# A change to a kernel

A Trainium2 kernel in raw Bass. Each change is traced through the code before it is run; then its result is given, and at the end why.

## The inputs

From the reference program:

~~~python
D_MODEL = 1024
BATCH = 1
SEQ = 512
DEPTH = 2
GRID_W = 64
CTX_LEN = 256
HEAD_DIM = 64
MIX_HALF = D_MODEL // 2
N_MOD = 9
D_FF = ((8 * D_MODEL // 3 + 127) // 128) * 128
EPS = 1e-6
ROPE_THETA = 10000.0
NEG = -1e30
N_EVEN = (DEPTH + 1) // 2
N_ODD = DEPTH // 2
A_HEADS = MIX_HALF // HEAD_DIM
A_KV_HEADS = A_HEADS // 4
WINDOW = 128
A_BLOCK = 128
A_W = A_HEADS * HEAD_DIM
A_KV = A_KV_HEADS * HEAD_DIM
B_GROUPS = MIX_HALF // HEAD_DIM
B_CHUNK = 128
B_W = B_GROUPS * HEAD_DIM
EVEN_SPLIT = [A_W, A_W + A_KV, A_W + 2 * A_KV, A_W + 2 * A_KV + B_W]
EVEN_IN = A_W + 2 * A_KV + 2 * B_W
EVEN_MIX = A_W + B_W
POOL_WINDOWS = (2, 4, 8, 16)
C_GROUPS = len(POOL_WINDOWS)
C_W = MIX_HALF
C_GROUP_W = C_W // C_GROUPS
D_HEADS = MIX_HALF // HEAD_DIM
D_W = D_HEADS * HEAD_DIM
NA_ROWS = 8
NA_COLS = 16
ODD_SPLIT = [C_W, C_W + D_W, C_W + 2 * D_W]
ODD_IN = C_W + 3 * D_W
ODD_MIX = C_W + D_W
DEPTH_2 = 1
HEAD_DIM_2 = 128
DN_HEADS = D_MODEL // 256
CONV_WIDTH = 4
CHUNK = 64
def setup_inputs(seed=0):
    out = dict(first_inputs(seed))
    for name, value in second_inputs(seed + 1).items():
        if name != "x":
            out[name + "_2"] = value
    return out
def setup_inputs(seed=0):
    import zlib
    import numpy as np
    out = dict(_drawn_inputs(seed))
    spreads = {}
    factors = {'ctx': 2.836,
     'a_q_gain': 8.0,
     'a_k_gain': 8.0,
     'a_sink': 8.0,
     'b_v_gain': 7.67,
     'b_bias': 3.44,
     'c_scale': 2.851,
     'd_q_gain': 8.0,
     'd_k_gain': 8.0,
     'd_rpb': 8.0,
     'norm_w_2': 5.685,
     'dn_dt_bias_2': 8.0,
     'dn_norm_w_2': 8.0,
     'q_norm_w_2': 8.0,
     'k_norm_w_2': 8.0}
    for name, (base, spread) in spreads.items():
        noise = np.random.default_rng([zlib.crc32(name.encode()), seed]).standard_normal(out[name].shape)
        drawn = base * np.exp(spread * noise) if base else spread * noise
        out[name] = jnp.asarray(drawn.astype(out[name].dtype))
    for name, factor in factors.items():
        out[name] = (out[name] * factor).astype(out[name].dtype)
    return out
~~~

## The kernel

This version passes the check below. Parts that the changes do not touch are left out, as marked.

~~~python
import concourse.bass as bass
from concourse import mybir
import math
import numpy as np
from contextlib import ExitStack
P = 128
D = 1024
KD = D // P
TX, TC = 512, 256
T = TX + TC
TZ = T + 2
ZROW = T + 64
# ... lines 13 to 24 left out
UNIT = WMAX // 2
UNITS = 7
HF = TX - P
# ... lines 28 to 44 left out
        self.name, self.tiles, self.chunks, self.mode = name, tiles, chunks, mode
# ... lines 46 to 62 left out
        self.first = k == 0 and stage.name.endswith("up0")
        self.made = (3, 4, 2) if k == 1 and stage.name.endswith("up0") else (0, 1, 2)
        self.order = (0, 1, 2, 3, 4, 6, 5) if self.first else tuple(range(UNITS))
def plan():
    stages = []
    for f in range(4):
        for i, (_, pairs) in enumerate(PARTS[f]):
# ... lines 70 to 79 left out
    second = [Stage("dn_in", 12, KD, "x"), Stage("dn_z", 4, KD, "x"), Stage("gates_dn", 8, KD, "x")]
# ... lines 81 to 86 left out
def stream(stages):
    ada = Stage("ada", ADA_START, 2, "own_x")
    tiles, mods = [], {}
# ... lines 90 to 101 left out
    for _ in range(ADA_START):
# ... lines 103 to 113 left out
def build(nc, t):
    f32, f32r = mybir.dt.float32, mybir.dt.float32r
    ALU, ACT, AX = mybir.AluOpType, mybir.ActivationFunctionType, mybir.AxisListType
    STAGES = plan()
    ST = {s.name: s for s in STAGES}
    TILES, ADA, MODS = stream(STAGES)
    PROD, NTILES = TILES[ADA_START:], len(TILES)
    ctx = ExitStack()
    with ctx:
        place = {"at": (nc.sbuf_base + 63) // 64 * 64}
# ... lines 124 to 127 left out
        def sb(name, at, shape, dt=f32):
            return nc.alloc_sbuf_tensor_at(name, [P] + list(shape), dt, offset=at)
# ... lines 130 to 136 left out
        FM_AT = region(words(5, UNIT))
        R_SIZE = 24 * words(T)
        R_AT = region(R_SIZE)
        SCR_AT = region(words(4, T))
# ... lines 141 to 153 left out
        ident = small("ident", [P])
# ... lines 155 to 162 left out
        ZQ_AT = region(words(4, P))
# ... lines 164 to 169 left out
        nmx = small("nmx", [4])
# ... lines 171 to 176 left out
        psum = ctx.enter_context(nc.psum_tensor("psum", [P, 4096], f32))
# ... lines 178 to 196 left out
        assert behind_last + words(D + ROW) <= hid_at and behind + words(D + ROW) <= R_AT + words(23, T)
        assert ZL_AT == ZH_AT + words(KD, ZROW)
        fgate = sb("fgate", SCR_AT, [2, FW])
        fup = sb("fup", SCR_AT + words(2, ROW), [2, FW])
        assert 4 * ROW <= 3 * T
        s_u = sb("s_u", SCR_AT + words(3, T), [FW])
        xin = sb("xin", ZH_AT, [6, D])
        adaw = sb("adaw", R_AT, [12, 1024])
        xsq = sb("xsq", SCR_AT, [2, D])
        rf = sb("rf", R_AT + words(23, T), [T])
        ev = sb("ev", R_AT, [15, T])
        e2 = R_AT + words(15, T)
# ... lines 209 to 214 left out
        assert e3 + words(6, 512) <= R_AT + words(23, T)
        epart = sb("epart", e3 + words(2, TX), [TX])
        esq = sb("esq", e3 + words(3, TX), [2, T])
# ... lines 218 to 227 stand in the diff
        er = sb("er", SCR_AT + words(4, 640) + words(3, P), [108])
        nsinks = sb("nsinks", SCR_AT + words(4, 640) + words(3, P) + words(112), [8])
        assert 4 * 640 + 3 * P + 120 <= 4 * T
        ox = sb("ox", R_AT, [8, TX])
        okv = sb("okv", R_AT + words(8, TX), [8, T])
        pcnt = sb("pcnt", R_AT + words(8, TX) + words(5, T), [4, TX])
        o2 = R_AT + words(8, TX) + words(8, T)
# ... lines 235 to 245 left out
        assert o3 + words(3, PADP) + words(4, P) + words(80) <= R_AT + words(23, T)
        assert 2 * 512 <= 3 * PADP
        od_s = sb("od_s", SCR_AT, [3, 512])
        osq = sb("osq", SCR_AT + words(2, T), [2, T])
        DW = TX + 4
        dn = sb("dn", R_AT, [12, DW])
# ... lines 252 to 298 left out
        def S(name):
            if name not in made:
                made[name] = ctx.enter_context(nc.semaphore(name))
            return made[name]
        raw_loaded = [S(f"raw_loaded{c}") if c % 2 == 0 else S(f"ada_loaded{c}") for c in range(2 * NRAW)]
        w_hi, w_lo, tile_done, drained = S("w_hi"), S("w_lo"), S("tile_done"), S("drained")
# ... lines 305 to 314 left out
        DUOS = []
        READS, COPIES = [0], [0]
        for tile in PROD:
            if isinstance(tile, Pair):
# ... lines 319 to 322 left out
                tile.waits = [[] for _ in range(UNITS)]
                if tile.first:
                    tile.banks, tile.sums_free = {0: 4, 1: 3, 2: 2, 3: 5, 4: 6, 6: 7, 5: 4}, banks.pop(0)
                    assert banks.pop(1) == tile.sums_free
                    tile.waits[5].append((snapped, copied + 1))
                    free = {2: (f_read, read + 1), 3: (f_read, read + 2), 5: (f_read, read + 3), 6: (f_read, read + 5),
                            7: (f_read, read + 6), 4: (f_gate, 3 * s + 2)}
                else:
                    a, b, c = (2, 3, 1) if odd else (4, 5, 0)
                    tile.banks = {0: a, 1: b, 2: a, 3: b, 4: a, 6: a, 5: c}
                    for step, sem, count in ((2, snapped, copied + 1), (3, snapped, copied + 2), (4, snapped, copied + 3),
                                             (6, f_read, read + 2)):
                        tile.waits[step].append((sem, count))
                    free = {a: (f_read, read + 4), b: (f_read, read + 1), c: (f_read, read + 3)}
                for step, bank in sorted(tile.banks.items()):
                    if bank in banks:
                        tile.waits[step].append(banks.pop(bank))
# ... lines 340 to 358 left out
            if tile.n in DR:
                last_in[slot] = (drained, DR[tile.n])
# ... lines 361 to 374 left out
        class Load:
# ... lines 376 to 383 left out
            def lo(self, a=0, b=None):
# ... lines 385 to 414 left out
        SPLITS, OWN, SUMS_AT = {}, {}, {}
# ... lines 416 to 430 left out
        for at in [(PROD[0].n, 0), (PROD[1].n, 0)]:
# ... lines 432 to 453 left out
        for n, beside in MODS.items():
# ... lines 455 to 461 left out
        def all_drained(stage):
            return DR[stage.n[-1]]
# ... lines 464 to 556 left out
        def chunk_products(stage, n, q, xh, xl):
            at = TILES[n].slot * stage.pitch
            hi, lo = hi_of(n), lo_of(n)
# ... lines 560 to 596 left out
        def act_tiles(act, stage, use=None):
# ... lines 598 to 742 left out
        EVEN, ODD, GROUPS = (5, UNITS + 1), (0, 3), ((5, 7), (2, 5), (0, 2))
# ... lines 744 to 749 left out
        def z_forms(act, k, c):
            raw_form, scale = forms(c // 2)[0], norm_scale(k)
            first, second = (EVEN, ODD)[c % 2]
# ... lines 753 to 756 left out
        def z_shifts(pool, k, c):
            layer, kind = NORM_SHIFT[k]
            raw_form = forms(c // 2)[0]
            first, second = (EVEN, ODD)[c % 2]
# ... lines 761 to 840 left out
        def norm_logs(act, k):
            act.wait_ge(n_sum, k + 1)
            at = norm_first(k)
            nc.scalar.activation(rf[:, at:T], psum[:, NPS[k] + at:NPS[k] + T], ACT.Ln,
                                 bias=eps_c[:, 0:1], scale=1.0 / D).then_inc(n_sd, 1)
# ... lines 846 to 855 left out
        def beside(pe, k, q):
# ... lines 857 to 876 left out
        def norm_act(act, k, tokens, scale, bias):
            act.wait_ge(n_sum, k + 1)
            nc.scalar.activation(ncol[:, 0:tokens // P], psum[:, NSUM:NSUM + tokens // P], ACT.Sqrt,
                                 bias=eps_c[:, 0:1], scale=1.0 / D).then_inc(n_sd, 1)
            act.wait_ge(mod_done, MOD_OF_NORM[k])
            for c in range(KD):
                act.wait_ge(n_t, c + 1)
                nc.scalar.activation(scr[:, c % 2, 0:tokens], scr[:, c % 2, 0:tokens], ACT.Identity,
                                     bias=bias(c, 0), scale=scale(c, 0)).then_inc(n_zf, 1)
# ... lines 886 to 963 left out
        def formed_act(act, f, up, pairs):
            for k, n in enumerate(up.n):
# ... lines 966 to 999 left out
                nc.scalar.activation(fgate[:, 1, 0:HF], fgate[:, 1, 0:HF], ACT.Silu,
                                     bias=fgate[:, 1, HF:HF + 1]).then_inc(f_silu, 1)
# ... lines 1002 to 1006 left out
                nc.scalar.activation(fgate[:, 0, TC:HF], fgate[:, 0, TC:HF], ACT.Silu,
                                     bias=fgate[:, 0, HF:HF + 1]).then_inc(silu_done, 1)
# ... lines 1009 to 1017 left out
        def formed_dve(dve, f, up, pairs):
            late = []
            for k, n in enumerate(up.n):
# ... lines 1021 to 1056 left out
                else:
                    own = [4, 5, 6] if OWN[n] or before.first else [2, 3, 4, 5, 6]
# ... lines 1059 to 1171 left out
        def ffn_act(act, f):
# ... lines 1173 to 1175 left out
            for up, down, pairs in ffn_parts(f):
                def silu(n, j):
# ... lines 1178 to 1186 left out
                    else:
                        act.wait_ge(gate_scaled, pairs + j // 2 + 1)
                        for g, _, _, a in up.parts:
                            part = to[:, a:a + (TX, TC)[g]]
                            last = nc.scalar.activation(part, part, ACT.Silu,
                                                        bias=gshift[:, j // 2 % 2, g:g + 1])
# ... lines 1193 to 1254 left out
        def link(eng, name, ins):
            chain[name] = chain.get(name, 0) + 1
            ins.then_inc(S(name + "_chain"), 1)
            eng.wait_ge(S(name + "_chain"), chain[name])
# ... lines 1259 to 1490 left out
        def head_roots(act, gr):
            act.wait_ge(hn_mm, gr.items[-1].k + 1)
            nc.scalar.activation(gr.rr[:, 0, 0:gr.total], psum[:, gr.sums:gr.sums + gr.total], ACT.Sqrt,
                                 bias=eps_c[:, 0:1], scale=gr.mean).then_inc(hn_sd, 1)
# ... lines 1495 to 1524 left out
        at_qk, at_s, at_e, at_p, at_t, at_pc, at_pv, at_o = [S("att_" + x) for x in
            ("scores", "scores_read", "exp", "probs", "transposed", "probs_t", "pv", "out")]
        O0, PT0 = 3072, 2048
        class Unit:
            def __init__(self, keys, segs, vals, out, s, pt):
                self.keys, self.segs, self.vals, self.out, self.s, self.pt = keys, segs, vals, out, s, pt
            def scores(self, c, w):
                return psum[:, 1024 + c:1024 + c + w]
            def probs(self, c, w):
                return self.s[:, self.i % 2, c:c + w]
# ... lines 1535 to 1545 left out
        def att_pe(pe, name, fill):
            us = units[name]
            for i in range(len(us) + 2):
                if i < len(us):
                    u = us[i]
                    if i >= 1:
                        pe.wait_ge(at_s, u.u)
                    for q, k, c, w in u.keys:
                        last = nc.tensor.matmul(u.scores(c, w), q, k, start=True, stop=True)
                    last.then_inc(at_qk, 1)
                if 1 <= i < len(us) + 1:
                    u = us[i - 1]
                    pe.wait_ge(at_p, u.u + 1)
                    if u.i >= 1:
                        pe.wait_ge(at_pc, u.u)
# ... lines 1561 to 1563 left out
                    last.then_inc(at_t, 1)
                if i > 1:
                    u = us[i - 2]
                    pe.wait_ge(at_pc, u.u + 1)
                    if u.i >= 1:
                        pe.wait_ge(at_o, u.u)
# ... lines 1570 to 1572 left out
                    last.then_inc(at_pv, 1)
                fill(att_fills(name)[i])
        def att_act(act, name, fill):
            us = units[name]
            for i in range(len(us) + 2):
                if 1 <= i < len(us) + 1:
                    u = us[i - 1]
                    act.wait_ge(at_t, u.u + 1)
                    if u.i >= 2:
                        act.wait_ge(at_pv, u.u - 1)
                    nc.scalar.activation(u.pt[:, u.u % 2, 0:len(u.vals) * P],
                                         psum[:, PT0:PT0 + len(u.vals) * P], ACT.Copy).then_inc(at_pc, 1)
                if i < len(us):
                    u = us[i]
                    w, k = len(u.vals) * P, u.u % 4
                    act.wait_ge(at_s, u.u + 1)
                    nc.scalar.activation(u.probs(0, w), u.probs(0, w), ACT.Exp, bias=nmx[:, k:k + 1],
                                         accum_out=rsum[:, k:k + 1]).then_inc(at_e, 1)
                fill(att_fills(name)[i])
        def att_dve(dve, name, fill, settle):
            us = units[name]
            def scale_scores(u):
                w, k = len(u.vals) * P, u.u % 4
                dve.wait_ge(at_qk, u.u + 1)
                if u.i > 1:
                    dve.wait_ge(at_t, u.u - 1)
# ... lines 1599 to 1602 left out
                link(dve, "dve", nc.vector.reduce_max(nmx[:, k:k + 1], u.probs(0, w), AX.X))
                nc.vector.tensor_scalar(nmx[:, k:k + 1], nmx[:, k:k + 1], -1.0, None, ALU.mult).then_inc(at_s, 1)
            def divide(u):
                w, k = len(u.vals) * P, u.u % 4
                dve.wait_ge(at_e, u.u + 1)
                link(dve, "dve", nc.vector.reciprocal(rinv[:, k:k + 1], rsum[:, k:k + 1]))
                nc.vector.tensor_scalar(u.probs(0, w), u.probs(0, w), rinv[:, k:k + 1], None,
                                        ALU.mult).then_inc(at_p, 1)
            for i in range(len(us) + 2):
# ... lines 1612 to 1615 left out
                if i < len(us):
                    divide(us[i])
                if i > 1:
                    u = us[i - 2]
                    dve.wait_ge(at_pv, u.u + 1)
                    nc.vector.tensor_copy(u.out, u.output()).then_inc(at_o, 1)
        ev_loaded, ev_mask_in = consts, S("masks_loaded")
        EV_IN = 16 * len(const_loads) + 48
        EQ, EU, EO = ST["ev_qkv"], ST["ev_uv"], ST["ev_out"]
        e_sq, e_sum, e_root, e_r, e_spr, e_kn, e_rot, e_part, e_rope = [S("ev_" + x) for x in
            ("sq", "sum", "root", "r", "spread", "k_normed", "rotated", "rot_parts", "roped")]
# ... lines 1627 to 1638 stand in the diff
            def __init__(self, *stages):
                self.units = [(s, k, q) for s in stages for k in range(s.tiles) for q in range(s.chunks)]
                self.at, self.late = 0, []
# ... lines 1642 to 1652 left out
        def even_pool(pool):
            pool.wait_ge(tile_done, done(EQ.n[0] - 1))
            pool.dma_start(ropea[:], t["c_ropea"]).then_inc(ev_loaded, 16)
            pool.dma_start(wst[:], t["wst"]).then_inc(ev_loaded, 16)
# ... lines 1657 to 1702 stand in the diff
        DRAIN, CUBE, TANH, GELU = at(-3, 0), at(-2, 1), at(-2, 2), at(-1, 3)
        VV_SQUARE, VV_GAIN, VV_SUM = [{i: k for i, k in x.items() if k < 4} for x in (at(-1, 3), at(0, 4), at(1, 5))]
        VV_ROOT = 15
        VV_STEPS = {16 + a: a for a in range(6)}
        MIX_STEPS = {34 + s: s for s in range(12)}
        CAT_ROWS = [QROW, QROW + 1, QROW + 2, UROW, UROW + 1, UROW + 2, UROW + 3, QROW + 3]
# ... lines 1709 to 1715 stand in the diff
                last = token_sums(c, sq[:, a * P:(a + 1) * P], pick)
            last.then_inc(sem, 1)
        def qk_sums(pe, i):
            pe.wait_ge(e_sq, i + 1)
            if i:
                pe.wait_ge(e_root, i)
            if i < 2:
                item_sums(pe, KROW + i, 6 * i, sel64[:, 18:19], e_sum, esq[:, i % 2])
# ... lines 1724 to 1730 left out
        def qk_square(act, i):
            row = KROW + i if i < 2 else QROW + i - 2
            act.wait_ge(drained, DR[EQ.n[row]])
            if i >= 2:
                act.wait_ge(e_sum, i - 1)
            nc.scalar.activation(esq[:, i % 2], ev[:, row, :], ACT.Square).then_inc(e_sq, 1)
        def qk_root(act, i):
            act.wait_ge(e_sum, i + 1)
            if i < 2:
                nc.scalar.activation(er[:, 6 * i:6 * i + 6], psum[:, E_SUM + 6 * i:E_SUM + 6 * i + 6], ACT.Sqrt,
                                     bias=eps_c[:, 0:1], scale=1.0 / 64).then_inc(e_root, 1)
            else:
                c = 12 * i - 12
                nc.scalar.activation(er[:, c:c + 12], psum[:, E_SUM + c:E_SUM + c + 12], ACT.Sqrt,
                                     bias=eps_c[:, 2:3], scale=1.0).then_inc(e_root, 1)
# ... lines 1746 to 1753 left out
        def k_spread(pe, i):
            pe.wait_ge(e_r, i + 1)
            if i:
                pe.wait_ge(e_kn, i)
# ... lines 1758 to 1762 left out
        def k_norm(dve, i):
            dve.wait_ge(e_spr, i + 1)
            nc.vector.scalar_tensor_tensor(ev[:, KROW + i, :], ev[:, KROW + i, :], cols[:, AK:AK + 1],
                                           psum[:, E_SPR:E_SPR + T], ALU.mult, ALU.mult).then_inc(e_kn, 1)
        ROTATIONS = [QROW, KROW, KROW + 1, QROW + 1, QROW + 2, QROW + 3]
        def rotate(pe, j):
            row = ROTATIONS[j]
            if row < 2:
                pe.wait_ge(e_kn, row + 1)
            else:
                pe.wait_ge(drained, DR[EQ.n[row]])
# ... lines 1774 to 1779 left out
        def rope(dve, j):
# ... lines 1781 to 1784 left out
            if j:
                dve.wait_ge(e_rope, j)
            nc.vector.tensor_tensor(epart[:], psum[:, E_ROT:E_ROT + TX], sin, ALU.mult).then_inc(e_part, 1)
# ... lines 1788 to 1794 left out
            nc.vector.tensor_tensor(x, x, epart[:], ALU.add).then_inc(e_rope, 1)
        def chunks_pe(pe, run, count):
            for s, k, q in run.take(count, True):
                n = s.n[k]
                if q == 0:
                    weights_ready(pe, n)
                last = chunk_products(s, n, q, zh, zl)
                if q == s.chunks - 1:
                    last.then_inc(tile_done, 1)
        def beside_act(act, run, i, count):
            row = lambda k: ev[:, VVROW + k, :]
            if i in DRAIN:
                k = DRAIN[i]
                act.wait_ge(drained, DR[EU.n[k]])
                if k:
                    act.wait_ge(g_done, k)
                else:
                    act.wait_ge(v_tr, 1)
                nc.scalar.activation(gpart[:], row(k), ACT.Square).then_inc(g_sq, 1)
            if i in TANH:
                k = TANH[i]
                act.wait_ge(g_cube, k + 1)
                nc.scalar.activation(gpart[:], gpart[:], ACT.Tanh, scale=GELU_CUBE * GELU_IN).then_inc(g_tanh, 1)
            for s, k, q in run.take(count, True):
                if q == 0:
                    hi_beside(act, s.n[k])
            if i in VV_SQUARE:
                k = VV_SQUARE[i]
                act.wait_ge(g_done, k + 1)
                if k >= 2:
                    act.wait_ge(v_sum, k - 1)
                nc.scalar.activation(esq[:, k % 2], row(k), ACT.Square, scale=0.5).then_inc(v_sq, 1)
            if i in VV_GAIN:
                k = VV_GAIN[i]
                nc.scalar.activation(row(k), row(k), ACT.Copy, scale=cols[:, BV + k:BV + k + 1]).then_inc(v_gained, 1)
            if i == VV_ROOT:
                act.wait_ge(v_sum, 4)
                nc.scalar.activation(vr[:], psum[:, E_SUM + 64:E_SUM + 112], ACT.Sqrt,
                                     bias=eps_c[:, 0:1], scale=1.0 / 64).then_inc(e_root, 1)
        def beside_dve(dve, run, i, count):
            row = lambda k: ev[:, VVROW + k, :]
            if i in DRAIN:
                k = DRAIN[i]
                drain_row(dve, EU, EU.n[k], ev[:, VVROW + k])
            if i in GELU:
                k = GELU[i]
                dve.wait_ge(g_tanh, k + 1)
                nc.vector.scalar_tensor_tensor(row(k), gpart[:], 1.0, row(k), ALU.add, ALU.mult).then_inc(g_done, 1)
            if i in CUBE:
                k = CUBE[i]
                dve.wait_ge(g_sq, k + 1)
                nc.vector.scalar_tensor_tensor(gpart[:], gpart[:], 1.0 / GELU_CUBE, row(k),
                                               ALU.add, ALU.mult).then_inc(g_cube, 1)
            for s, k, q in run.take(count, True):
                if q == 0:
                    lo_beside(dve, s.n[k])
            if i == VV_ROOT + 1:
                dve.wait_ge(e_root, 7)
                link(dve, "dve", nc.vector.reciprocal(vr[:], vr[:]))
                nc.vector.tensor_scalar(vr[:], vr[:], 0.5, None, ALU.mult).then_inc(e_r, 1)
# ... lines 1855 to 1863 left out
        def vv_rows_dve(dve, a):
            dve.wait_ge(e_r, 7)
            dve.wait_ge(vv_tr, a + 1)
            by_head = lambda ap: ap.rearrange("p (m h d) -> p m h d", m=4, h=2)
            r = vr[:].rearrange("p (m a h) -> p a m h", m=4, a=6)[:, a]
            nc.vector.tensor_tensor(by_head(vvt[:, a, :]), by_head(psum[:, E_MIX:E_MIX + 512]),
                                    r.unsqueeze(3).to_broadcast([P, 4, 2, 64]), ALU.mult).then_inc(vv_cp, 1)
# ... lines 1871 to 1883 left out
        def mix_dve(dve, s):
            a, first = s % 6, s // 6 * 2
            mix = psum[:, E_MIX:E_MIX + 256].rearrange("p (m n) -> p m n", m=2)
            dve.wait_ge(mx_mm, s + 1)
            link(dve, "dve", nc.vector.tensor_tensor(mb[:], mix, bbias[:, first:first + 2], ALU.add))
            u = ev[:, UROW + first:UROW + first + 2, a * P:(a + 1) * P]
            nc.vector.scalar_tensor_tensor(u, mb[:], 0.5, u, ALU.mult, ALU.mult).then_inc(mx_d, 1)
        CAT_PARTS = ((0, TX, TC), (TX, T, 0))
        def cat_hi(act, j):
            c, row = CAT_CHUNKS[j], CAT_ROWS[j]
            if row >= UROW:
                act.wait_ge(mx_d, 6 if c < 2 else 12)
            else:
                act.wait_ge(at_o, 12 * (c - 4) + 12)
            for s, e, to in CAT_PARTS:
                last = nc.scalar.activation(zh[:, c, to:to + e - s], ev[:, row, s:e], ACT.Copy)
            last.then_inc(ev_cat_hi, 1)
        def cat_lo(dve, j):
            c, row = CAT_CHUNKS[j], CAT_ROWS[j]
            dve.wait_ge(ev_cat_hi, j + 1)
            for s, e, to in CAT_PARTS:
                last = nc.vector.tensor_tensor(zl[:, c, to:to + e - s], ev[:, row, s:e],
                                               zh[:, c, to:to + e - s], ALU.subtract)
            last.then_inc(ev_cat_lo, 1)
        def even_pe(pe):
# ... lines 1909 to 1919 left out
            run = Along(EU)
            for turn in range(EV_TURNS):
                if turn == 0:
# ... lines 1923 to 1925 left out
                if turn == 1:
                    pe.wait_ge(e_kn, 2)
                    for a in range(6):
                        last = nc.tensor.transpose(psum[:, E_VT + a * P:E_VT + (a + 1) * P],
                                                   ev[:, VROW, a * P:(a + 1) * P], ident[:])
# ... lines 1931 to 1933 left out
                if turn == 2:
                    rotate(pe, 3)
                    qk_sums(pe, 5)
                if turn == 3:
                    rotate(pe, 4)
                if turn == 4:
# ... lines 1940 to 2005 stand in the diff
        def even_act(act):
            def along(n, k):
                if k == 0:
# ... lines 2009 to 2014 left out
            act_tiles(act, EQ, along)
            run = Along(EU)
            for turn in range(EV_TURNS):
# ... lines 2018 to 2058 stand in the diff
            def along(n, k):
                if k == 2:
                    dve.wait_ge(n_r, 2)
                    nc.vector.tensor_scalar(permqe[:], perm_a[:], cols[:, AQ:AQ + 1], None, ALU.mult).then_inc(e_perm, 1)
# ... lines 2063 to 2070 left out
            drain_to(dve, EQ, ev, norm=1, then=along)
            run = Along(EU)
            for turn in range(EV_TURNS):
                if turn == 0:
                    k_norm(dve, 1)
                rope(dve, turn + 1)
                if turn == 1:
                    dve.wait_ge(v_tr, 1)
                    for d in range(2):
                        last = nc.vector.tensor_copy(vdup[:, :, :, d, :], psum[:, E_VT:E_VT + T]
                                                     .rearrange("p (a g d) -> p a g d", a=6, g=2))
                    last.then_inc(v_cp, 1)
# ... lines 2083 to 2092 stand in the diff
                r = slice(u.k, u.k + 1)
                dve.wait_ge(at_sink, i + 1)
                link(dve, "dve", nc.vector.tensor_tensor(rsum[:, r], rsum[:, r], esink[:, r], ALU.add))
                link(dve, "dve", nc.vector.reciprocal(rinv[:, r], rsum[:, r]))
                nc.vector.tensor_scalar(u.probs(), u.probs(), rinv[:, r], None, ALU.mult).then_inc(at_p, 1)
            def maximum(i):
                u = EUNITS[i]
                m = nmx[:, u.k:u.k + 1]
# ... lines 2101 to 2124 stand in the diff
        OX, OKV0, OKV, OO = ST["od_in_x"], ST["od_in_kv0"], ST["od_in_kv"], ST["od_out"]
        od_loaded, OD_IN = consts, EV_IN + 32
        nb_in = [S("nb_or_swa_loaded0"), S("nb_or_swa_loaded1")]
        q_padded = S("odd_query_padded")
        pool_in, pool_mm, pool_cp = S("pooled"), S("pool_sum"), S("pool_copied")
        o_sq, o_sum, o_factors, o_rep, o_spr, o_kn, o_vals, o_cat_hi, o_cat_lo = [S("odd_" + x) for x in
            ("sq", "sum", "factors", "repeated", "spread", "k_normed", "values_turned", "cat_hi", "cat_lo")]
# ... lines 2132 to 2142 left out
        class OddUnit:
            def __init__(self, i):
                self.i, self.u, self.hd, self.n = i, total["u"] + i, i // 4, i % 4
                self.pair = i >= len(OD_CHUNKS) + 2
                self.second = i > len(OD_CHUNKS) + 2
# ... lines 2148 to 2150 left out
                if self.n < 3:
                    at, self.bias = self.n * P, nbias[:, self.hd % 2, 0:512]
                    self.keys = [(k[:, at:at + 256], 0, 256), (k[:, TX:T], 256, 256)]
                    tiles = (self.n, self.n + 1, 4, 5)
                else:
                    self.bias = nbias[:, self.hd % 2, 256:768]
                    self.keys = [(k[:, TX:T], 0, 256), (k[:, 0:P], 256, P), (k[:, 3 * P:TX], 256 + P, P)]
                    tiles = (4, 5, 0, 3)
# ... lines 2159 to 2167 left out
            def scores(self):
                at = O_S[self.pair and self.i % 2]
                return psum[:, at:at + 512]
            def probs(self):
                return od_s[:, self.i % 3, :]
# ... lines 2173 to 2203 left out
        def odd_pool(pool):
# ... lines 2205 to 2216 left out
            for hd in range(2, 8):
                pool.wait_ge(at_s, OU0 + 4 * (hd - 1))
# ... lines 2219 to 2231 left out
        def q_square(act, m):
            act.wait_ge(drained, DR[OX.n[4 + m]])
# ... lines 2234 to 2242 left out
        def k_square(act, m):
            act.wait_ge(drained, kv_done(m, 0))
# ... lines 2245 to 2260 left out
        def od_root(act, k):
# ... lines 2262 to 2265 left out
            nc.scalar.activation(f, psum[:, O_AUX:O_AUX + f.shape[-1]], ACT.Sqrt,
                                 bias=eps_c[:, 0:1], scale=1.0 / 64).then_inc(o_factors, 1)
# ... lines 2268 to 2270 left out
        def k_repeat(act, m):
            act.wait_ge(o_factors, factors(m + 1))
            nc.scalar.activation(osq[:, m % 2, :].rearrange("p (n d) -> p n d", n=12),
                                 od_factors(m + 1).unsqueeze(2).to_broadcast([P, 12, 64]),
                                 ACT.Copy).then_inc(o_rep, 1)
# ... lines 2276 to 2333 left out
        def odd_pe(pe):
# ... lines 2335 to 2365 left out
            def score(i):
                u = OUNITS[i]
                if i % 4 == 0:
                    pe.wait_ge(q_padded, 2 * u.m + 2)
                    pe.wait_ge(o_kn, 2 * u.m + 2)
                if i == len(OD_CHUNKS) + 3:
                    pe.wait_ge(drained, all_drained(OKV))
                if i:
                    pe.wait_ge(at_s, u.u - u.second)
                for k, c, w in u.keys:
                    last = nc.tensor.matmul(u.scores()[:, c:c + w], u.query, k, start=True, stop=True)
                last.then_inc(at_qk, 1)
            def transposes(i):
                u = OUNITS[i]
                pe.wait_ge(at_p, u.u + 1)
                if i:
                    pe.wait_ge(at_pc, u.u)
                for j in range(4):
                    last = nc.tensor.transpose(psum[:, O_PT + j * P:O_PT + (j + 1) * P],
                                               u.probs()[:, j * P:(j + 1) * P], ident[:])
                last.then_inc(at_t, 1)
            def values(i):
                pair = OUNITS[i:i + 2]
                pe.wait_ge(at_pc, pair[1].u + 1)
                if i % 8 == 0:
                    pe.wait_ge(o_vals, copied(pair[0].m, 1))
                if i:
                    pe.wait_ge(at_o, pair[0].u - 2 * pair[0].second)
                for j in range(4):
                    for u in pair:
                        last = nc.tensor.matmul(u.sums(), u.vals[j], od_pt[:, u.i % 2, j * P:(j + 1) * P],
                                                start=j == 0, stop=j == 3)
                last.then_inc(at_pv, 2)
# ... lines 2399 to 2482 left out
        def odd_dve(dve):
# ... lines 2484 to 2551 left out
            def divide(u):
                r = slice(u.k, u.k + 1)
                dve.wait_ge(at_e, u.u + 1)
                link(dve, "dve", nc.vector.reciprocal(rinv[:, r], rsum[:, r]))
                nc.vector.tensor_scalar(u.probs(), u.probs(), rinv[:, r], None, ALU.mult).then_inc(at_p, 1)
# ... lines 2557 to 2590 left out
        def along_pe(pe, run, count, then=None):
# ... lines 2592 to 2644 left out
        def bank(b, n=512):
# ... lines 2646 to 3126 left out
        for hd in range(4):
# ... lines 3128 to 3468 left out
        for first in heads:
# ... lines 3470 to 3496 left out
    j, at = i // 32, i % 32 * 16 + i // 32 * 4
# ... lines 3498 to 3503 left out
        lo, hi = np.clip(tok - w // 2, 0, TX), np.clip(tok + w - w // 2, 0, TX)
# ... lines 3505 to 3524 left out
    first = [0, 2, 1, 3]
# ... lines 3526 to 3537 left out
        for j, (at, pairs) in enumerate(PARTS[i]):
# ... lines 3539 to 3593 left out
~~~

## The check

Each version is built for the chip and then run in the instruction-level simulator with its race detector on. The run must end, and the outputs must be finite and agree with the reference within bounds. A version can fail by a data race, a semaphore race, a deadlock, NaN or inf, wrong values, a read of memory that it has not written, or a refusal by the build. The simulator fills memory that was never written with NaN and refuses most reads of bytes that still belong to an earlier tile. The race detector takes semaphore waits and drains, with what follows from them, as order. Queue order serves between TensorE's matmuls and transposes, except in the row-tile case below; on another engine it does not order a compute instruction's write after an earlier compute instruction's read, whatever the distance. It also counts as data races, when nothing orders them, two engines on one PSUM bank and 32-partition quadrant, reads included; two matmuls from different row tiles of one tiling mode into one bank and quadrant; and two Pool instructions in which different Q7 cores both read or both write the same 16 partitions, the cores being counted from each operand's start partition. A wait on an engine's compute instruction covers its earlier compute instructions. Most reads of SBUF or PSUM bytes last written under another tensor's name are refused, padding included.

## Change 1, to the kernel above

~~~diff
--- before.py
+++ after.py
@@ -218,10 +218,7 @@
         assert 3 * TX + 2 * T <= 6 * 512
         gpart = sb("gpart", R_AT + words(2, T), [T])
         mb = sb("mb", R_AT + words(2, T), [2, P])
-        zq = sb("zq", ZQ_AT, [4, P], f32r)
-        kh = sb("kh", FM_AT, [2, T], f32r)
-        kl = sb("kl", R_AT, [2, T], f32r)
-        ev_s = sb("ev_s", SCR_AT, [2, 640])
+        ev_s = [sb("ev_s", SCR_AT, [2, 640]), sb("ev_s_odd", FM_AT, [2, 640])]
         ev_pt = sb("ev_pt", SCR_AT + words(2, 640), [2, 640])
         ev_mask = sb("ev_mask", SCR_AT + words(4, 640), [2 * P])
         permqe = sb("permqe", SCR_AT + words(4, 640) + words(2, P), [P])
@@ -1627,12 +1624,11 @@
         e_perm, v_tr, v_cp, v_sq, v_sum, v_gained = [S(x) for x in
             ("ev_perm", "v_transposed", "v_copied", "vv_sq", "vv_sum", "vv_gained")]
         g_sq, g_cube, g_tanh, g_done = [S(x) for x in ("gelu_sq", "gelu_cube", "gelu_tanh", "gelu_done")]
-        at_sink, zq_lo = S("att_sink"), S("ev_query_lo")
-        ek_hi, eq_hi, ek_lo = e_sq, e_sq, e_kn
-        EK_HI, EQ_HI, EK_LO = 6, 9, 2
+        at_sink, ctx_done = S("att_sink"), S("ev_context_scores")
         vv_tr, vv_cp, mx_mm, mx_d, ev_cat_hi, ev_cat_lo = [S(x) for x in
             ("vv_transposed", "vv_copied", "mix_sum", "mix_done", "ev_cat_hi", "ev_cat_lo")]
-        E_SUM, E_SPR, E_ROT, E_VT, E_S, E_PT, E_OUT, E_MIX = 3584, 2048, 3072, 2048, 1024, 2048, 3072, 3584
+        E_SUM, E_SPR, E_ROT, E_VT, E_PT, E_OUT, E_MIX = 3584, 2048, 3072, 2048, 2560, 3200, 3584
+        E_CTX = 1536
         KROW, VROW, QROW, VVROW, UROW = 0, 2, 3, 7, 11
         GELU_CUBE, GELU_IN = 0.044715, math.sqrt(2 / math.pi)
         class Along:
@@ -1657,46 +1653,44 @@
             pool.dma_start(bbias[:], t["bbias"]).then_inc(ev_loaded, 16)
             pool.wait_ge(n_sum, 2)
             pool.dma_start(ev_mask[:], t["c_ev_mask"]).then_inc(ev_mask_in, 16)
-            for i, u in enumerate(EUNITS):
-                if i < 4:
-                    pool.wait_ge(eq_hi, EQ_HI)
-                else:
-                    pool.wait_ge(at_pc, i - 3)
-                nc.gpsimd.tensor_tensor(u.place[u.beside], u.query, u.place[u.r], ALU.subtract).then_inc(zq_lo, 1)
         class EvenUnit:
             def __init__(self, u, hd, n):
                 self.u, self.hd, self.n = u, hd, n
                 r = self.r = slice(hd % 2 * 64, hd % 2 * 64 + 64)
-                self.beside = slice(64 - r.start, 128 - r.start)
                 g, s = hd // 4, slice(n * P, (n + 1) * P)
-                self.place = zq[:, hd % 2 * 2 + n % 2, :]
                 lo, hi = (max(n - 1, 0), min(n + 1, 3)) if n < 4 else (0, -1)
                 self.local = (hi - lo + 1) * P
-                self.keys = [((kh[:, g, TX:T], kl[:, g, TX:T]), 256, 256)]
-                if self.local:
-                    near = slice(lo * P, (hi + 1) * P)
-                    self.keys.append(((kh[:, g, near], kl[:, g, near]), 512, self.local))
-                self.own_s = 1024 if u < SECOND_S or u % 2 else 0
+                ctx, near = ev[r, KROW + g, TX:T], ev[r, KROW + g, lo * P:(hi + 1) * P]
+                if hd % 2 == 0:
+                    self.c0, at = E_CTX + 256, E_CTX + 512
+                    self.keys = [(ctx, self.c0, 256)] + [(near, at, self.local)] * (n < 4)
+                else:
+                    self.c0 = at = E_CTX - (self.local if n < 4 else 384)
+                    self.keys = [(near, at, self.local), (ctx, E_CTX, 256)] if n < 4 else [(ctx, at, 256)]
                 self.masks, self.mask_pe = None, []
-                if u >= SECOND_S:
-                    self.mask_pe = [(512, 0)] * (0 < n < 4) + [(512 + (n > 0) * P + P, P)] * (n < 3)
+                if u >= MASK_PE:
+                    self.mask_pe = [(at, 0)] * (0 < n < 4) + [(at + (n > 0) * P + P, P)] * (n < 3)
                 elif n in (1, 2):
-                    self.masks = (self.scores(512, 3 * P).rearrange("p (a k) -> p a k", a=3)[:, 0:3:2, :],
+                    self.masks = (psum[:, at:at + 3 * P].rearrange("p (a k) -> p a k", a=3)[:, 0:3:2, :],
                                   ev_mask[:].rearrange("p (a k) -> p a k", a=2))
                 elif n < 4:
-                    self.masks = (self.scores(512 + (n == 0) * P, P), ev_mask[:, (n == 0) * P:(n == 0) * P + P])
-                tiles = [4, 5] + list(range(lo, hi + 1))
+                    self.masks = (psum[:, at + (n == 0) * P:at + (n == 0) * P + P],
+                                  ev_mask[:, (n == 0) * P:(n == 0) * P + P])
+                own = list(range(lo, hi + 1))
+                tiles = [4, 5] + own if hd % 2 == 0 else own + [4, 5]
                 self.vals = [vdup[:, x, g, hd % 2, :] for x in tiles]
-                self.c0, self.w, self.k = 256, len(tiles) * P, u % 4
+                self.w, self.k = len(tiles) * P, u % 4
                 self.factor = 12 + 12 * (hd // 2) + 2 * n + hd % 2
                 self.query, self.pair_out = ev[r, QROW + hd // 2, s], ev[:, QROW + hd // 2, s]
-            def scores(self, c, w):
-                return psum[:, self.own_s + c:self.own_s + c + w]
+            def scores(self):
+                return psum[:, self.c0:self.c0 + self.w]
             def probs(self):
-                return ev_s[:, self.u % 2, 0:self.w]
-        SECOND_S = 32
+                return ev_s[self.u // 2 % 2][:, self.u % 2, 0:self.w]
+        MASK_PE = 32
         EUNITS = [EvenUnit(12 * m + 2 * n + j, 2 * m + j, n) for m in range(4) for n in range(6) for j in range(2)]
+        EPAIRS = [EUNITS[i:i + 2] for i in range(0, len(EUNITS), 2)]
         NE = total["u"] = len(EUNITS)
+        NEP = len(EPAIRS)
         EV_TURNS = 5
         def at(first, later):
             return {(5 * k - 5 + later if k else first): k for k in range(8)}
@@ -1709,7 +1703,7 @@
         CAT_CHUNKS = [4, 5, 6, 0, 1, 2, 3, 7]
         CAT_STEPS = {31: 0, 33: 1, 38: 2, 42: 3, 44: 4, 47: 5, 48: 6}
         def chunks_at(i):
-            return (1, 2, 1, 2, 2)[(i - 1) % 5] if i else 2
+            return 0 if i > 31 else (1, 2, 1, 2, 2)[(i - 1) % 5] if i else 2
         def item_sums(pe, row, at, pick, sem, sq):
             for a in range(6):
                 c = E_SUM + at + a * pick.shape[-1]
@@ -1940,66 +1934,69 @@
                     rotate(pe, 5)
                 chunks_pe(pe, run, 3)
             pe.wait_ge(v_cp, 1)
-            pe.wait_ge(ek_lo, EK_LO + 2)
+            pe.wait_ge(e_rope, 6)
             pe.wait_ge(drained, all_drained(EQ))
             pe.wait_ge(ev_mask_in, 16)
-            def score(i):
-                u = EUNITS[i]
-                pe.wait_ge(zq_lo, i + 1)
-                if i == SECOND_S:
-                    pe.wait_ge(drained, all_drained(EU))
-                elif i:
-                    pe.wait_ge(at_e, i if i < SECOND_S else i - 1)
-                for (k_hi, k_lo), c, w in u.keys:
-                    masks = u.mask_pe if c == 512 else []
-                    nc.tensor.matmul(u.scores(c, w), u.place, k_hi, start=True, stop=False)
-                    last = nc.tensor.matmul(u.scores(c, w), u.place, k_lo, start=False, stop=not masks)
-                    for at, m in masks:
-                        last = nc.tensor.matmul(u.scores(at, P), ident[:], ev_mask[:, m:m + P], start=False,
-                                                stop=(at, m) == masks[-1])
-                last.then_inc(at_qk, 1)
-            def transposes(i):
-                u = EUNITS[i]
-                pe.wait_ge(at_p, i + 1)
-                if i >= 1:
-                    pe.wait_ge(at_pc, i)
+            def score(p):
+                pair = EPAIRS[p]
+                if p:
+                    pe.wait_ge(at_e, 2 * p)
+                for j in range(len(pair[0].keys)):
+                    for u in pair:
+                        k, c, w = u.keys[j]
+                        own = [c <= at < c + w for at, _ in u.mask_pe]
+                        if j and c == E_CTX:
+                            pe.wait_ge(ctx_done, p + 1)
+                        last = nc.tensor.matmul(psum[:, c:c + w], u.query, k, start=True, stop=not any(own))
+                        if j == 0 and u is pair[0]:
+                            last.then_inc(ctx_done, 1)
+                for u in pair:
+                    for at, m in u.mask_pe:
+                        last = nc.tensor.matmul(psum[:, at:at + P], ident[:], ev_mask[:, m:m + P], start=False,
+                                                stop=(at, m) == u.mask_pe[-1])
+                last.then_inc(at_qk, 2)
+            def transposes(u):
+                pe.wait_ge(at_p, u.u + 1)
+                if u.u >= 1:
+                    pe.wait_ge(at_pc, u.u)
                 for j in range(len(u.vals)):
+                    if j == 4 and u.u >= 2:
+                        pe.wait_ge(at_o, u.u // 2 * 2 - 2)
                     last = nc.tensor.transpose(psum[:, E_PT + j * P:E_PT + (j + 1) * P],
                                                u.probs()[:, j * P:(j + 1) * P], ident[:])
                 last.then_inc(at_t, 1)
-            def values(i):
-                pair = EUNITS[i:i + 2]
-                pe.wait_ge(at_pc, i + 2)
-                if i >= 2:
-                    pe.wait_ge(at_o, i)
-                tiles = len(pair[0].vals)
+            def values(pair):
+                first, second = pair
+                pe.wait_ge(at_pc, second.u + 1)
+                if first.u:
+                    pe.wait_ge(at_o, first.u)
+                tiles = len(first.vals)
                 for j in range(tiles):
                     for u in pair:
                         last = nc.tensor.matmul(psum[u.r, E_OUT:E_OUT + P], u.vals[j],
                                                 ev_pt[:, u.u % 2, j * P:(j + 1) * P],
                                                 start=j == 0, stop=j == tiles - 1)
                 last.then_inc(at_pv, 2)
-            for i in range(SECOND_S + 1):
-                score(i)
-                chunks_pe(pe, run, chunks_at(i))
+            def beside_units(i):
                 if i in VV_SUM:
                     vv_sums(pe, VV_SUM[i])
-                if i >= 3 and i % 2:
-                    values(i - 3)
-                if i >= 1:
-                    transposes(i - 1)
                 if i in VV_STEPS:
                     vv_rows_pe(pe, VV_STEPS[i])
-            score(SECOND_S + 1)
-            for i in range(SECOND_S + 1, NE + 2):
-                if i + 1 < NE:
-                    score(i + 1)
-                if i % 2:
-                    values(i - 3)
-                if i <= NE:
-                    transposes(i - 1)
                 if i in MIX_STEPS:
                     mix_pe(pe, MIX_STEPS[i])
+            for p in range(NEP + 2):
+                if p < NEP:
+                    score(p)
+                chunks_pe(pe, run, chunks_at(2 * p))
+                if p >= 2:
+                    values(EPAIRS[p - 2])
+                if 1 <= p <= NEP:
+                    transposes(EPAIRS[p - 1][0])
+                beside_units(2 * p)
+                chunks_pe(pe, run, chunks_at(2 * p + 1))
+                if 1 <= p <= NEP:
+                    transposes(EPAIRS[p - 1][1])
+                beside_units(2 * p + 1)
             def chunk_there(q):
                 pe.wait_ge(ev_cat_lo, CAT_CHUNKS.index(q) + 1)
             products(pe, EO, zh, zl, ready=chunk_there)
@@ -2018,41 +2015,30 @@
                 if turn < 3:
                     qk_root(act, turn + 3)
                 beside_act(act, run, turn - EV_TURNS, 3)
-                if turn in (2, 3):
-                    act.wait_ge(e_rope, turn)
-                    nc.scalar.activation(kh[:, turn - 2, :], ev[:, KROW + turn - 2, :], ACT.Copy).then_inc(ek_hi, 1)
-            def query_hi(i):
-                u = EUNITS[i]
-                return nc.scalar.activation(u.place[u.r], u.query, ACT.Copy)
-            act.wait_ge(e_rope, 6)
-            for i in range(4):
-                last = query_hi(i)
-            last.then_inc(eq_hi, 1)
-            for i in range(NE + 2):
-                if i < NE:
-                    u = EUNITS[i]
-                    act.wait_ge(at_s, i + 1)
-                    nc.scalar.activation(u.probs(), u.scores(u.c0, u.w), ACT.Exp, bias=nmx[:, u.k:u.k + 1],
+            def copy_turned(u):
+                act.wait_ge(at_t, u.u + 1)
+                if u.u >= 2:
+                    act.wait_ge(at_pv, u.u // 2 * 2)
+                nc.scalar.activation(ev_pt[:, u.u % 2, 0:u.w], psum[:, E_PT:E_PT + u.w], ACT.Copy).then_inc(at_pc, 1)
+            for p in range(NEP + 2):
+                if p < NEP:
+                    act.wait_ge(at_s, EPAIRS[p][1].u + 1)
+                for u in EPAIRS[p] if p < NEP else ():
+                    nc.scalar.activation(u.probs(), u.scores(), ACT.Exp, bias=nmx[:, u.k:u.k + 1],
                                          scale=er[:, u.factor:u.factor + 1],
                                          accum_out=rsum[:, u.k:u.k + 1]).then_inc(at_e, 1)
                     nc.scalar.activation(esink[:, u.k:u.k + 1], cols[:, SINK + u.hd:SINK + u.hd + 1], ACT.Exp,
                                          bias=nmx[:, u.k:u.k + 1]).then_inc(at_sink, 1)
-                if 1 <= i < NE - 3:
-                    act.wait_ge(at_qk, i)
-                    query_hi(i + 3)
-                if 1 <= i <= NE:
-                    u = EUNITS[i - 1]
-                    act.wait_ge(at_t, i)
-                    if i >= 3:
-                        act.wait_ge(at_pv, (i - 1) // 2 * 2)
-                    nc.scalar.activation(ev_pt[:, u.u % 2, 0:u.w], psum[:, E_PT:E_PT + u.w], ACT.Copy).then_inc(at_pc, 1)
-                if i >= 3 and i % 2:
-                    u = EUNITS[i - 3]
-                    act.wait_ge(at_pv, i - 1)
+                if p >= 2:
+                    u = EPAIRS[p - 2][0]
+                    act.wait_ge(at_pv, u.u + 2)
                     nc.scalar.activation(u.pair_out, psum[:, E_OUT:E_OUT + P], ACT.Copy).then_inc(at_o, 2)
-                beside_act(act, run, i, chunks_at(i))
-                if i in CAT_STEPS:
-                    cat_hi(act, CAT_STEPS[i])
+                for i in (2 * p, 2 * p + 1):
+                    if 1 <= p <= NEP:
+                        copy_turned(EPAIRS[p - 1][i % 2])
+                    beside_act(act, run, i, chunks_at(i))
+                    if i in CAT_STEPS:
+                        cat_hi(act, CAT_STEPS[i])
             cat_hi(act, 7)
             form_act(act, 2, EO)
         def even_dve(dve):
@@ -2083,10 +2069,6 @@
                 if 1 <= turn <= 3:
                     qk_factor(dve, turn + 2)
                 beside_dve(dve, run, turn - EV_TURNS, 3)
-                if turn >= 3:
-                    g = turn - 3
-                    dve.wait_ge(ek_hi, EK_HI + g + 1)
-                    nc.vector.tensor_tensor(kl[:, g, :], ev[:, KROW + g, :], kh[:, g, :], ALU.subtract).then_inc(ek_lo, 1)
             dve.wait_ge(e_r, 6)
             def divide(i):
                 u = EUNITS[i]
@@ -2101,24 +2083,24 @@
                 dve.wait_ge(at_qk, i + 1)
                 if u.masks:
                     link(dve, "dve", nc.vector.tensor_tensor(u.masks[0], u.masks[0], u.masks[1], ALU.add))
-                link(dve, "dve", nc.vector.reduce_max(m, u.scores(u.c0, u.w), AX.X))
+                link(dve, "dve", nc.vector.reduce_max(m, u.scores(), AX.X))
                 nc.vector.tensor_scalar(m, m, er[:, 48 + u.factor:49 + u.factor], nsinks[:, u.hd:u.hd + 1],
                                         ALU.mult, ALU.min).then_inc(at_s, 1)
             dve.wait_ge(ev_mask_in, 16)
-            for i in range(NE + 2):
-                if SECOND_S <= i < NE:
-                    maximum(i)
-                if 1 <= i <= NE:
-                    divide(i - 1)
-                if i < SECOND_S:
-                    maximum(i)
-                if i - 1 in VV_STEPS:
-                    vv_rows_dve(dve, VV_STEPS[i - 1])
-                if i - 1 in MIX_STEPS:
-                    mix_dve(dve, MIX_STEPS[i - 1])
-                beside_dve(dve, run, i, chunks_at(i - 1) if i else 0)
-                if i - 1 in CAT_STEPS:
-                    cat_lo(dve, CAT_STEPS[i - 1])
+            for p in range(NEP + 2):
+                if p < NEP:
+                    maximum(2 * p)
+                    maximum(2 * p + 1)
+                for i in (2 * p, 2 * p + 1):
+                    if i - 1 in VV_STEPS:
+                        vv_rows_dve(dve, VV_STEPS[i - 1])
+                    if i - 1 in MIX_STEPS:
+                        mix_dve(dve, MIX_STEPS[i - 1])
+                    if p < NEP:
+                        divide(i)
+                    beside_dve(dve, run, i, chunks_at(i - 1) if i else 0)
+                    if i - 1 in CAT_STEPS:
+                        cat_lo(dve, CAT_STEPS[i - 1])
             cat_lo(dve, 7)
             dve.wait_ge(mod_done, 12)
             form_dve(dve, 2, EO, lambda c, g: mod[:, 0, 5, c, g:g + 1])
~~~

### Trace

1. The diff, hunk by hunk.
 - Buffers: `zq`, `kh` and `kl` go. `ev_s` becomes two tensors, `[2, 640]` at SCR_AT and `ev_s_odd` at FM_AT.
 - Semaphores: `zq_lo` and the ek/eq aliases go and `ctx_done` arrives. E_PT moves to 2560, E_OUT to 3200, and E_CTX = 1536 is new.
 - Pool loses its query subtraction. EvenUnit gets key columns around E_CTX and reads fp32 `ev` directly; `EPAIRS` is new.
 - `chunks_at` returns 0 past 31.
 - PE: `score` by pair, `transposes` with a wait on `at_o` at j == 4, `values` by pair, a new loop.
 - ACT: the hi copies go; the loop runs by pair.
 - DVE: the kl subtraction goes; both maxima come first, then the divides.

2. PSUM map, 512 fp32 per bank. An even head with three local tiles has context at 1792–2047 (bank 3) and near keys at 2048–2431 (bank 4). An odd head has near keys at 1152–1535 (bank 2) and context at 1536–1791 (bank 3). For n ≥ 4 the even head uses 1792–2047 and the odd head 1152–1407. No matmul crosses a bank. E_PT with five tiles covers 2560–3199: bank 5, plus 3072–3199 of bank 6. E_OUT is 3200–3327, also bank 6. So the fifth transposed tile shares bank 6 with the output sums.

3. Do the two row tiles of a pair collide in bank 3? Queries lie on partitions 0–63 and 64–127, so the score matmuls are different row tiles. At j = 0 the even one writes bank 3 and the odd one bank 2. At j = 1 the even one writes bank 4, and the odd one reaches bank 3 only after `pe.wait_ge(ctx_done, p + 1)`. The increment `last.then_inc(ctx_done, 1)` comes once per pair, also for n ≥ 4, so the count is p + 1. Closed. The next pair's context follows `pe.wait_ge(at_e, 2 * p)`, behind both exps of pair p−1.

4. Do ACT and DVE meet in bank 3? ACT waits `at_s` ≥ second.u + 1 before either exp, so both maxima are over. DVE waits `at_qk` ≥ i + 1, and `at_qk` rises by 2 after the last matmul or mask of the pair. Closed.

5. Mask accumulation. Near matmuls start a bank of their own (4 or 2), with `stop=not any(own)`; the identity matmuls add with start=False. The odd head's context start in bank 3 clears only bits that nobody accumulates on. For n = 0 the mask goes to `at + P`, for n = 3 to `at`, for n = 1 and 2 to tiles 0 and 2. Context placement and `tiles` order agree for both parities: context first for even, last for odd.

6. Operands and storage. The old scheme placed the query's hi half in `u.place[u.r]` and its lo half on the opposite 64 partitions, against one `kh[:, g]`; both halves of a K row therefore held the same head, and `ev[r, KROW + g, ...]` is consistent. `pe.wait_ge(e_rope, 6)` covers all six rotations. `ev_s_odd` takes 1280 words where `kh` took 1536, and the exps write it before any read.

7. Reuse of `ev_s`. Exp of pair p overwrites the buffer of pair p−2. ACT has by then run copy_turned of pair p−2 in its iteration p−1, which waited on `at_t` for those units. The statistics repeat modulo 4, that is, pair p−2; the DVE divide of pair p−1 precedes the maxima of pair p, and each divide waits on `at_sink`. Closed.

8. `ev_pt`: copy_turned for pair P waits `at_pv` ≥ 2P, so values of pair P−1 have finished reading. Values of pair P wait `at_pc` ≥ second.u + 1. Closed.

9. Is bank 6 ordered between PE and ACT? The PE order in iteration p is `score(p)`, chunks, `values(EPAIRS[p - 2])`, `transposes(EPAIRS[p - 1][0])`. Take p = 2. Values of pair 0 write 3200–3327 and raise `at_pv` to 2. Then unit 2 (n = 1, five tiles) is transposed. At j = 4 the wait is `pe.wait_ge(at_o, u.u // 2 * 2 - 2)`, with u.u = 2: at_o ≥ 0, which holds at once. The transpose then writes 3072–3199, bank 6, all partitions.

10. Meanwhile ACT in iteration 2 runs the exps of units 4 and 5, then `act.wait_ge(at_pv, u.u + 2)` with u.u = 0, then reads `psum[:, E_OUT:E_OUT + P]` for pair 0 in bank 6 and raises `at_o` to 2. For that read to precede the fifth transpose PE would need at_o ≥ 2. Nothing orders the read before or after the transpose through `at_o`.

11. Could another wait order them? `transposes(unit 2)` waits `at_p` ≥ 3: divide(2), in DVE iteration 1, needing only ACT's iteration 1 exps. It waits `at_pc` ≥ 2: the copy of unit 1, also in ACT's iteration 1. Both precede ACT's iteration 2 read. PE's chunks come before values and cannot wait on a read that itself waits on those values. In the other direction, the read's waits are `at_s` ≥ 6 and `at_pv` ≥ 2, neither of which follows from the transpose of unit 2. So the accesses are unordered.

12. A middle trip, p = 8: pair 7 has n = 1, unit 14. The wait is at_o ≥ 12, which means pairs 0–5 have been read. Values of pair 6 have just been issued, and their reading gives 14. Again one pair short. The first trip is no exception. The pair's second unit is safe: `at_pc` ≥ u.u there waits for the first unit's copy, which comes after ACT's output read in its own iteration.

13. Does disjoint column range excuse it? Columns 3072–3199 and 3200–3327 differ, but the Trainium skill's PSUM page says a TensorE write and a ScalarE read on one bank and quadrant at the same time collide even at disjoint columns. The race rule counts the same pair.

14. Deadlock, briefly. PE's `values(p-2)` needs copies made in ACT iteration p−1; ACT iteration p needs `at_s` of pair p, from DVE maxima fed by `score(p)`, which PE issues first in p. DVE's divides need only exps. PE's mix step 34 precedes DVE's use at i = 35. No cycle shows. Chunks through i = 31 offer 15 + 2 + 49 = 66 for EU's 64 (8 tiles of 8), so zero after 31 loses none. The hidden parts of `Along.take` cannot be checked.

15. Weighing. The layouts, pairing and score semaphores hold. The one fault is the fifth transposed tile in bank 6: its `at_o` count is one pair too low, so it is unordered with ACT's read of the previous pair's sums, from unit 2 on. No printed wait covers it. The forecast is a data race by PSUM bank conflict, met early in the attention loop.

Verdict before the run: it fails with a data race (chance of passing: 5 in 100).

### Result

The version failed with a data race.

~~~text
PsumBankConflict: PSUM bank conflict (core 0): Activation READ(psum) and the earlier PE WRITE(psum) both use PSUM bank 6, partitions 0-31, and nothing orders them: the earlier instruction is PE instruction #3966 and engine Activation is only synchronized with PE instructions through #3961.
Prior Instruction I-18392 :  PE Matmult wait:S[att_out]>=0 out=[dt.float32@psum_set+3072:[[4096, 128], [1, 128]]] in=[dt.float32@ident_60_set:[[128, 128], [1, 128]], dt.float32@ev_s_odd_114_set+512:[[1280, 128], [1, 128]]] start_tensor_calc=True stop_tensor_calc=True is_transpose=True tile_size=(128, 128) tile_position=(0, 0)  update:S[att_transposed]++1
Current Instruction I-2108 : ACT Activation out=[dt.float32@ev_103_set+2304:[[11520, 128], [1, 128]]] in=[dt.float32@psum_set+3200:[[4096, 128], [1, 128]], 0, 1, 0] func=ActivationFunctionType.Copy  update:S[att_out]+=2
~~~

## Trying a fix

Steps 9 to 12 found this. PE instruction 3966, the fifth transpose into bank 6, waits att_out>=0; I-2108 on ACT reads 3200 for pair 0 and raises att_out by 2. The j == 4 wait must count `u.u // 2 * 2`, which includes the preceding pair's read.

~~~diff
--- before.py
+++ after.py
@@ -1962,5 +1962,5 @@
                 for j in range(len(u.vals)):
                     if j == 4 and u.u >= 2:
-                        pe.wait_ge(at_o, u.u // 2 * 2 - 2)
+                        pe.wait_ge(at_o, u.u // 2 * 2)
                     last = nc.tensor.transpose(psum[:, E_PT + j * P:E_PT + (j + 1) * P],
                                                u.probs()[:, j * P:(j + 1) * P], ident[:])
~~~

For units 2 and 3 the wait becomes 2, which is pair 0's read. In iteration p that read needs values of pair p-2, issued before the transpose, and maxima of pair p, fed by `score(p)` at the start of the iteration, so no cycle shows. The other risks lie in left-out lines: the deleted Pool loop carried waits on `at_pc`, and later users of FM_AT now meet `ev_s_odd`. A pass is more likely than not. Chance of passing: 73 in 100.

The patched version passed the check.

The run confirms that `u.u // 2 * 2` orders the fifth transpose behind ACT's read; the patched version was not run on a chip. The patch cures the fault. The fifth transpose of a pair's first unit, with what PE issues behind it, now waits for that read and so also for the exps that ACT issues before it. The second unit of a pair already had this order through `at_pc`. The worry over left-out users of FM_AT was a guess, and no fault showed there. No other printed place needs mending.

## Why change 1 failed

The deciding rule is the check's: two engines on one PSUM bank and 32-partition quadrant need an order, reads included. Before the change the banks themselves kept these lines apart: the turned tiles started at 2048 and five of them ended at 2687, in banks 4 and 5, while the output sums lay in bank 6.

A chip would be exposed too: the Trainium skill's PSUM page measures a TensorE write against a ScalarE read in one bank and quadrant, disjoint columns included, as `PSUM_COLLISION`, with reads mostly returning wrong data. That needs overlap in time; not run.

The trace in hindsight. The forecast was right. Steps 9 to 11 decided it, and the message names the same pair of accesses.

Step 12 holds as well. Pairs run six to a head pair, so pair 7 is n = 1 with first unit 14, transposed at p = 8; its wait is 12, where ACT's read of pair 6 gives 14.

Step 14 rests partly on left-out lines, `Along.take` and EU's size. The patched version's pass settles the deadlock doubt in the simulator.

To carry over. When PSUM regions are moved so that a long tile run spills into a bank another engine reads, recount the guarding semaphore at the first trip and check that it reaches the latest read of that bank that nothing else orders, not the one before.
